# A change to a kernel

A Trainium2 kernel in raw Bass. Each change is traced through the code before it is run; then its result is given, and at the end why.

## The inputs

From the reference program:

~~~python
D_MODEL = 1024
BATCH = 1
SEQ = 256
DEPTH = 1
CHUNK = 64
D_MIX = D_MODEL
CONV_WIDTH = D_MIX // 2
CONV_GROUPS = 8
CONV_K = 3
HGRN_WIDTH = D_MIX - CONV_WIDTH
HGRN_HEADS = 4
HGRN_DK = HGRN_WIDTH // HGRN_HEADS
HGRN_DV = HGRN_WIDTH // HGRN_HEADS
N_PROJ_SLOTS = 7
PROJ_WIDTH = 3 * CONV_WIDTH + 4 * HGRN_WIDTH
MEM_LEN = 256
XATTN_HEADS = 4
XATTN_HEAD_DIM = D_MODEL // XATTN_HEADS
N_GROUPS = 4
EXPERTS_PER_GROUP = 4
N_EXPERTS = N_GROUPS * EXPERTS_PER_GROUP
TOPK_IN_GROUP = 2
D_EXPERT = D_MODEL // 2
EPS = 1e-6
D_RNN = 1344
LRU_BLOCKS = 4
LRU_BLOCK_W = D_RNN // LRU_BLOCKS
CONV_W = 4
LRU_C = 8.0
N_HEADS = 16
HEAD_DIM = 64
N_KV_GROUPS = 4
HEADS_PER_GROUP = N_HEADS // N_KV_GROUPS
CMP_BLOCK = 32
CMP_STRIDE = 16
SEL_BLOCK = 64
N_SELECT = 16
WINDOW = 512
PHI_HIDDEN = 256
Q_BLOCK = 32
SEL_FORCED = 1e4
NEG_INF = -1e30
REL_BUCKETS = 32
REL_MAX_DIST = 128
D_FF = 4 * D_MODEL
NORM_EPS = 1e-6
Q_W = N_HEADS * HEAD_DIM
KV_W = N_KV_GROUPS * HEAD_DIM
def setup_inputs(seed=0):
    out = dict(first_inputs(seed))
    for name, value in second_inputs(seed + 1).items():
        if name != "x":
            out[name + "_2"] = value
    return out
def setup_inputs(seed=0):
    import zlib
    import numpy as np
    out = dict(_drawn_inputs(seed))
    spreads = {}
    factors = {'hgrn_norm': 3.069,
     'xattn_norm': 8.0,
     'mem_norm': 8.0,
     'b_group': 59.445,
     'b_expert': 24.98,
     'gate_a_b_2': 8.0,
     'gate_x_b_2': 5.295,
     'phi_k_pe_2': 8.0,
     'phi_v_pe_2': 3.624,
     'q_norm_2': 8.0,
     'kc_norm_2': 8.0,
     'ks_norm_2': 8.0,
     'kw_norm_2': 8.0,
     'ffn_norm': 5.204}
    for name, (base, spread) in spreads.items():
        noise = np.random.default_rng([zlib.crc32(name.encode()), seed]).standard_normal(out[name].shape)
        drawn = base * np.exp(spread * noise) if base else spread * noise
        out[name] = __import__('jax').numpy.asarray(drawn.astype(out[name].dtype))
    for name, factor in factors.items():
        out[name] = (out[name] * factor).astype(out[name].dtype)
    return out
~~~

## The kernel

This version passes the check below. Parts that the changes do not touch are left out, as marked.

~~~python
from contextlib import ExitStack
import numpy as np
import concourse.bass as bass
from concourse import mybir
F32 = mybir.dt.float32
F32R = mybir.dt.float32r
ALU = mybir.AluOpType
ACT = mybir.ActivationFunctionType
AX = mybir.AxisListType
EPS = 1e-6
SLOT = 2048
RING = 4
HIGH = 3
# ... lines 14 to 20 stand in the diff
PAIRED = (4, 5, 10)
MIXED = 10
TILES_OF = ((0, 1), (0, 1), (0, 1), (1,), (2,), (2,), (3,), (3,), (3,), (4,), (4,), (4,), (4,))
FIRST_STEP = {0: 0, 1: 0, 2: 4, 3: 6, 4: 9}
LAST_STEP = {0: 2, 1: 3, 2: 5, 3: 10, 4: 12}
SCATTERED_IN = {4: 0, 5: 1, 7: 2, 12: 3}
TURNED_IN = {2: 2, 4: 3, 7: 4}
SLOTS_OF = (slice(512, 640), slice(384, 512), slice(0, 128), slice(256, 384), slice(128, 256))
HIDDEN = [(x, t) for x in range(STEPS) for t in TILES_OF[x]]
PARTS = len(HIDDEN)
def parts_of(x):
    return [(y, t) for y, (x_, t) in enumerate(HIDDEN) if x_ == x]
def hidden_lows(y):
    return sum(x not in PAIRED for x, _ in HIDDEN[:y + 1])
def step_of(part):
    return HIDDEN[part][0]
def units_of(name, x):
    first = 2 * sum(len(LOADED[x_]) for x_ in range(x))
    n = len(LOADED[x])
    return [((name, first + n * u + a), *LOADED[x][a], u) for u in range(2) for a in range(n)]
SOURCE = {key: (place, position, u) for name in ("gate", "up", "down") for x in range(STEPS) for key, place, position, u in units_of(name, x)}
WHOLE = {key for name in ("gate", "up", "down") for x in PAIRED for key, _, _, _ in units_of(name, x)} | {("w1", j) for j in range(4)}
MIX_OUT = (2, 3, 0, 1)
def unit_plan():
    p = []
    def add(name, js, parts=128, n=2048):
        for j in js:
            p.append(((name, j), parts, n))
    for t in ("hf", "hq", "hi", "k", "v", "hg", "cc", "cx", "cb"):
        add(t, range(4 if t in ("k", "v") else 2))
    add("out", MIX_OUT)
    for t in ("q", "o"):
        add(t, range(4))
    for x in range(STEPS + 1):
        for name in ("gate", "up"):
            if x < STEPS:
                add(name, [key[1] for key, _, _, _ in units_of(name, x)])
        if x > 0:
            add("down", [key[1] for key, _, _, _ in units_of("down", x - 1)])
    for t in ("kcvc", "ksvs", "kwvw", "q2a", "q2b"):
        add(t, range(2))
    add("w1", range(2))
    add("ug", range(1), n=1792)
    add("w1", range(2, 4))
    add("ug", range(1, 6), n=1792)
    for name, j in ATT_FILL + RNN:
        parts, n = {"ur": (128, 1792), "lru": (112, 2016), "pa": (112, 1536)}.get(name, (128, 2048))
        add(name, [j], parts, n)
    add("out2", range(4))
    add("min", range(2))
    for j in range(1, 8):
        add("min", (2 * j, 2 * j + 1))
        add("mout", (2 * j - 2, 2 * j - 1))
    add("mout", (14, 15))
    return p
def stored():
    experts = [((t, 2 * e + u), 128, 2048) for e in range(16) for t in ("gate", "up", "down") for u in range(2)]
    return experts + [unit for unit in unit_plan() if unit[0][0] not in ("gate", "up", "down")]
CST = [("ident", 128), ("ones", 128), ("nh", 16), ("rev", 128), ("sel", 143), ("scan", 256), ("bdiag", 128),
       ("rowm", 2), ("eight", 8)]
CROSS_N = 128
CST_FIRST = 272
MOE_CST = [("slots", 512), ("iota64", 128), ("tri", 128), ("gid", 4), ("rgid", 4), ("seg", 50), ("ids", 16), ("tie", 16),
# ... lines 84 to 111 left out
n_sq n_rs n_dg n_ev n_mu n_hi n_lo sw_hi sw sv_d sv_a sp ev_a ev_d x_add xf x4
# ... lines 113 to 127 left out
def build(nc, x, mem, cst, sml, bcon, fng, moe, weights, table, out):
# ... lines 129 to 139 left out
    slots, before = [], []
# ... lines 141 to 150 left out
    with ExitStack() as ctx:
# ... lines 152 to 171 left out
        X = place(2048).re("p (i f) -> p i f", i=2).f
# ... lines 173 to 179 left out
        banks = [ctx.enter_context(nc.psum_tensor(f"bank{i}", [128, 512], F32)) for i in range(8)]
# ... lines 181 to 252 left out
        PA = room2(2 * 128 * TILES).re("p (i s) -> p i s", i=2)
# ... lines 254 to 256 left out
        PTR = [room2(256).re("p (i t) -> p i t", i=2) for _ in range(4)]
        CW = [room(5) for _ in range(TILES)]
# ... lines 259 to 286 left out
        YE, YEH = (room2(1024).re("p (h f) -> p h f", h=2) for _ in range(2))
# ... lines 288 to 362 left out
        def added(call, a):
            return 4 * call + ORDER.index(a) + 1
        FINAL = [(a, slice((a % 2) * 512, (a % 2) * 512 + 512)) for a in range(3)] + [(3, slice(512, 768)), (3, slice(768, 1024))]
        bank_at, full = {}, {}
# ... lines 367 to 391 left out
        def _(e):
# ... lines 393 to 395 left out
            begun, ended = set(), set()
            def let_go():
                begun.difference_update(ended)
                ended.clear()
            def take(key):
                order = [b for b in rotation[0]]
                while order[rotation[1] % len(order)] in begun:
                    rotation[1] += 1
                b = order[rotation[1] % len(order)]
                rotation[1] += 1
                bank_at[key] = b
                if b in freed:
                    e.wait_ge(s[freed[b][0]], freed[b][1])
                return b
# ... lines 410 to 429 left out
            def turn_added(q, call, a):
                e.wait_ge(s["x_add"], added(call, a))
# ... lines 432 to 479 left out
            def proj_t(name, j, c, nk, M, src, evac):
# ... lines 481 to 483 left out
                if c == 0:
                    b = take(key)
                    begun.add(b)
# ... lines 487 to 493 left out
                if c == 1:
                    m.then_inc(s["w_used"], 1)
                    ended.add(b)
                    freed[b] = (evac, READ_AT[key] if evac in ("ev_a", "ev_d") else j + 1)
            def proj_r(name, j0, u, i, src):
# ... lines 499 to 503 left out
                if u == 0:
                    begun.add(take((name, j0, i)))
# ... lines 506 to 515 left out
                if u == 1:
                    ended.add(b)
                    freed[b] = ("ev_a", READ_AT[name, j0 + i])
            def logits(a):
# ... lines 520 to 523 left out
                begun.add(b)
# ... lines 525 to 529 left out
                if hf == 1:
                    full["rl", i] = done(m)
                    ended.add(b)
# ... lines 533 to 543 left out
            def add_back(call, keys, lhs, q=None):
                bs = [take(("add", call, a)) for a in range(4)]
                nk = 2 * len(keys)
                for ui, key in enumerate(keys):
# ... lines 548 to 550 left out
                    for a in ORDER:
# ... lines 552 to 560 left out
                        if ui == len(keys) - 1 and q is not None and a in (2, 1):
                            turn_added(q, call, 2 - a if a == 2 else 2)
                for a in range(4):
                    freed[bs[a]] = ("x_add", added(call, a))
                if q is not None:
# ... lines 566 to 603 left out
            def cross_blocks(width):
# ... lines 605 to 615 left out
                if width == 16:
                    begun.update(take(("cr", i)) for i in range(2))
# ... lines 618 to 630 left out
                if width == 64:
                    for i in range(2):
                        ended.add(bank_at["cr", i])
# ... lines 634 to 706 left out
            def scores(h):
                b = take(("xs", h))
# ... lines 709 to 713 left out
                full["xs", h] = done(m)
# ... lines 715 to 755 left out
            def in_bank(key, evac, release):
                b = take(key)
                begun.add(b)
# ... lines 759 to 780 left out
            def gather():
                e.wait_ge(s["xn_l"], 2)
                e.wait_ge(s["pa"], 1)
                for c in range(8):
# ... lines 785 to 787 left out
                    for i in range(2):
                        for src in (XMH, XM):
                            m = e.matmul(banks[b][:, :], src.r[:, i, 128 * c:128 * c + 128], PA.r[:, i, 128:640], start=i == 0 and src is XMH, stop=i == 1 and src is XM)
                    full["xg", c] = done(m)
                    freed[b] = ("xg_l", c + 1)
            def gather_pairs():
                e.wait_ge(s["pa"], 2)
                for half in range(2):
                    b = take(("xg4", half))
                    for k in range(4):
                        c = 4 * half + k
                        for i in range(2):
                            for src in (XMH, XM):
                                m = e.matmul(banks[b][:, 128 * k:128 * k + 128], src.r[:, i, 128 * c:128 * c + 128], PA.r[:, i, 0:128],
                                             start=i == 0 and src is XMH, stop=i == 1 and src is XM)
                    full["xg4", half] = done(m)
                    freed[b] = ("xg_f", half + 1)
            def tile_in(name, x):
# ... lines 806 to 842 left out
                ended.update(bs)
# ... lines 844 to 850 left out
                    full["th", y] = done(m)
                    freed[b] = ("ht_h", y + 1) if x in PAIRED else ("ht_l", hidden_lows(y))
            def tile_out(x, between=None):
                parts, units = parts_of(x), units_of("down", x)
                for y, t in parts:
                    if x == FIRST_STEP[t]:
                        for a in range(2):
                            in_bank(("dn", t, a), "y_l", 2 * t + a + 1)
                    if x not in PAIRED:
                        e.wait_ge(s["ht_l"], hidden_lows(y))
                    else:
                        e.wait_ge(s["ht_h"], y + 1)
                for u in range(2):
                    if x not in PAIRED:
                        n = at[units[u][0]]
                        e.wait_ge(s["w_lo"], number[n] + 1)
                        wh, wl = high_of(n).re("p (k f) -> p k f", k=2), slot_of(n).re("p (k f) -> p k f", k=2)
                        for y, t in parts:
                            last_of_all = y == parts[-1][0]
                            for a in range(2):
                                f = slice(a * 512, (a + 1) * 512)
                                for kk in range(2):
                                    k = 2 * u + kk
                                    m = mm3(banks[bank_at["dn", t, a]][:, :], HTH[y % 2][:, k, :], HT_[y % 2][:, k, :], wh[:, kk, f], wl[:, kk, f],
                                            x == FIRST_STEP[t] and k == 0, x in (LAST_STEP[t], MIXED - 2) and k == 3)
                                if x == LAST_STEP[t] and u == 1 and not (a == 1 and last_of_all):
                                    full["dn", t, a] = done(m)
                        m.then_inc(s["w_used"], 1)
                    else:
                        (y, t), = parts
                        into = (3, 4) if x == MIXED else (t, t)
                        ns = [at[key] for key, _, _, half in units if half == u]
                        for n in ns:
                            e.wait_ge(*landed(n))
                        ws = [slot_of(n).f.rearrange("p (k f) -> p k f", k=2) for n in ns]
                        for a in range(2):
                            f = slice(a * 512, (a + 1) * 512)
                            for kk in range(2):
                                k = 2 * u + kk
                                for half in range(2):
                                    d = slice(64 * half, 64 * half + 64)
                                    m = e.matmul(banks[bank_at["dn", into[half], a]][d, :], HT_[y % 2].f[:, k, d], ws[half][:, kk, f],
                                                 start=x == FIRST_STEP[into[half]] and k == 0, stop=x == LAST_STEP[into[half]] and k == 3,
                                                 skip_group_check=True)
                                    if a == 1 and kk == 1:
                                        m.then_inc(s["w_used"], 1)
                            if x == LAST_STEP[into[0]] and u == 1 and a == 0:
                                full["dn", into[0], a] = done(m)
                    if u == 0 and between is not None:
                        between()
            def turn_tile(t):
                sl = SLOTS_OF[t]
                b = take(("pt", t))
                for i in range(2):
                    e.transpose(banks[b][:, i * 128:(i + 1) * 128], PA.r[:, i, sl].bitcast(F32), ident)
                for i in range(2):
                    m = e.matmul(banks[b][:, 256:261], PA.r[:, i, sl].bitcast(F32), O5[:, i, :], start=i == 0, stop=i == 1)
                full["pt", t] = done(m)
                freed[b] = ("pt", t + 1)
            def scatter(t):
                ended.update(bank_at["dn", t, a] for a in range(2))
                let_go()
# ... lines 913 to 924 stand in the diff
            keep_busy("logits", 3)
            counts()
            ranks()
            keep_busy("ranks", 2)
            gather()
            gather_pairs()
            tile_in("gate", 0)
            e.wait_ge(s["cmb"], 1)
            turn_tile(0)
            turn_tile(1)
            tile_in("up", 0)
            for x in range(1, STEPS):
                tile_in("gate", x)
                turn_hidden(x - 1)
                if x in SCATTERED_IN:
                    scatter(SCATTERED_IN[x])
                tile_in("up", x)
                if x in TURNED_IN:
                    turn_tile(TURNED_IN[x])
                tile_out(x - 1, None if x < STEPS - 1 else lambda: turn_hidden(STEPS - 1))
            tile_out(STEPS - 1)
            scatter(TILES - 1)
            turn_added(4, OUT2 - 1, 0)
            turn_added(4, OUT2 - 1, 2)
            turn_added(4, OUT2 - 1, 1)
            turn_added(4, OUT2 - 1, 3)
            XRR = (XR, XRH)
            proj_turned("kcvc", 4, XRR, "ev_d")
            for c in range(2):
                proj_t("kcvc", 1, c, 8, 128, XRR, "ev_d")
            for name in ("ksvs", "kwvw", "q2a", "q2b"):
                if name == "kwvw":
                    b = take("bi")
                    e.wait_ge(s["l_b"], 16)
                    full["bi"] = done(e.matmul(banks[b][0:16, :], S("rel")[0:32, :], PCC[0:32, 0:512], start=True, stop=True))
                    freed[b] = ("bi_t", 1)
                if name == "q2a":
                    wait_turn(5)
                for u in range(2):
                    for i in range(2):
                        proj_r(name, 0, u, i, XTT if name in ("q2a", "q2b") else XRR)
                    if name == "ksvs" and u == 0:
                        scale_row(4)
                        scale_row(5)
            hidden_kv = take(("w1", 0))
            begun.add(hidden_kv)
            def half_kv(u):
                if u == 0:
                    e.wait_ge(s["bl"], 2)
                for p in range(2):
                    e.wait_ge(*landed(at["w1", 2 * u + p]))
                ws = [slot_of(at["w1", 2 * u + p]).f.rearrange("p (i f) -> p i f", i=8) for p in range(2)]
                for ii in range(8):
                    i = 8 * u + ii
                    for p in range(2):
                        m = e.matmul(banks[hidden_kv][64 * p:64 * p + 60, 0:256], BL[p].f[:, i, :, :].rearrange("p g c -> p (g c)"), ws[p][:, ii, :],
                                     start=i == 0, stop=i == 15, skip_group_check=True)
                        if ii == 7:
                            m.then_inc(s["w_used"], 1)
            half_kv(0)
            b = take("gn")
            for k in range(8):
# ... lines 987 to 992 left out
            ended.add(hidden_kv)
# ... lines 994 to 1143 left out
            def lru(bk):
# ... lines 1145 to 1149 left out
                for x_ in range(2):
                    for c0, cn in ((0, 2), (2, 1)):
# ... lines 1152 to 1157 left out
                        begun.add(b)
                        ended.add(b)
# ... lines 1160 to 1192 left out
            add_back(OUT2, [("out2", j) for j in range(4)], m_lhs, 6)
# ... lines 1194 to 1227 left out
        def _(e):
# ... lines 1229 to 1256 left out
            def high_and_square(q, r, call):
                _, _, _, dst, dst_high, _ = TURNS[q]
                for n in range(2):
                    for a in ORDER[2 * n:2 * n + 2]:
                        e.wait_ge(s["x_add"], added(call, a))
# ... lines 1262 to 1380 left out
            fill_mix(8)
            high_of_half(0)
            high_of_half(1)
            for f in range(9, 17):
                fill_mix(f)
            for j in MIX_OUT:
                ahead(("out", j))
            high_and_square(2, 2, 0)
            e.dma_start(MOE, moe).then_inc(s["l_g"], 16)
            def weights_of(h):
                e.wait_ge(s["xs_mx"], h + 1)
                for i in range(2):
                    a = 2 * h + i
                    m = e.activation(PX[:, a, :], banks[bank_at["xs", h]][:, i * 256:(i + 1) * 256], ACT.Exp, scale=xsc[:, i:i + 1],
                                     bias=xmx[:, a:a + 1], accum_out=xsm[:, a:a + 1])
                m.then_inc(s["xs_e"], 1)
            def turned_shares(h):
                e.wait_ge(s["pe_done"], full["xt", h])
                e.activation(PT[:, :, h, :], banks[bank_at["xt", h]][:, :].rearrange("p (m t) -> p m t", m=2), ACT.Copy).then_inc(s["xt_a"], 1)
            for j in range(3):
                ahead(("q", j))
                copy_out(("q", j), QX[pair(j)])
            ahead(("q", 3))
            weights_of(0)
            copy_out(("q", 3), QX[pair(3)])
            weights_of(1)
            turned_shares(0)
            weights_of(2)
            weights_of(3)
            turned_shares(2)
            for h in range(4):
                e.wait_ge(s["pe_done"], full["xo", h])
                e.activation(OT[pair(h)].f, banks[bank_at["xo", h]][:, :].rearrange("p (c t) -> p c t", c=2), ACT.Copy).then_inc(s["xo_c"], 1)
                e.wait_ge(s["xo_c"], h + 1)
                e.activation(OTH[pair(h)].r, OT[pair(h)].f, ACT.Copy).then_inc(s["xo_h"], 1)
            for j in range(2):
                ahead(("o", j))
            def rows_high(a):
                f = (slice(None), a // 2, slice(512 * (a % 2), 512 * (a % 2) + 512))
                e.activation(XMH.r[f], X[f], ACT.Copy).then_inc(s["xn_h"], 1)
            for a in (0, 2):
                e.wait_ge(s["x_add"], added(1, a))
                square(3, X, a)
                rows_high(a)
            e.wait_ge(s["x_add"], added(1, 1))
            square(3, X, 1)
            e.wait_ge(s["pe_done"], full["turn", 3, 1])
            e.activation(XT[tile_cut(1, 0)].f, banks[bank_at["turn", 3, 1]][:, :].rearrange("p (j t) -> p j t", j=4), ACT.Copy).then_inc(s["n_ea"], 1)
            e.wait_ge(s["x_add"], added(1, 3))
            square(3, X, 3)
            rows_high(1)
            rows_high(3)
            e.dma_start(FB, fng).then_inc(s["l_f"], 16)
            def gathered(c):
                e.wait_ge(s["pe_done"], full["xg", c])
                e.activation(XGH.r[:, c, :], banks[bank_at["xg", c]][:, :], ACT.Copy, scale=S("g_ffn")[:, c:c + 1]).then_inc(s["xg_h"], 1)
            def hidden_high(x):
                for y, _ in parts_of(x):
                    e.wait_ge(s["pe_done"], full["th", y])
                    if y >= 2:
                        wait_unit(units_of("down", step_of(y - 2))[-1][0])
                    dst = HT_[y % 2].f if x in PAIRED else HTH[y % 2].r
                    e.activation(dst, banks[bank_at["th", y]][:, :].rearrange("p (c s) -> p c s", c=4), ACT.Copy).then_inc(s["ht_h"], 1)
            def outcome_high(t):
                if t:
                    e.wait_ge(s["pe_done"], full["add", 1 + t, 3])
                for h in range(2):
                    if ("dn", t, h) in full:
                        e.wait_ge(s["pe_done"], full["dn", t, h])
                    else:
                        wait_unit(units_of("down", LAST_STEP[t])[-1][0])
                    e.activation(YEH.r[:, h, :], banks[bank_at["dn", t, h]][:, :], ACT.Copy).then_inc(s["y_h"], 1)
            def gates(x):
                for y, t in parts_of(x):
                    if ("gate", y) in full:
                        e.wait_ge(s["pe_done"], full["gate", y])
                    else:
                        wait_unit(units_of("gate", x)[-1][0])
                    e.wait_ge(s["pt"], t + 1)
                    if y >= 2:
                        e.wait_ge(s["ev_d"], READ_AT["hid", y - 2])
                    read_out(("silu", y), e.activation(HG[y % 2], banks[bank_at["gate", y]][:, :], ACT.Silu,
                                                       scale=CWM[:, 1:2] if x == MIXED else CW[t][:, 4:5]))
            def first_gate_high(part):
                n, f = at["gate", 0], slice(1024 * part, 1024 * part + 1024)
                if part == 0:
                    e.wait_ge(s["w_used"], split_unit[number[n] - HIGH] + 1)
                    e.wait_ge(s["g_w"], 16)
                else:
                    e.wait_ge(*landed(n))
                e.activation(high_of(n)[:, f].r, slot_of(n)[:, f].f, ACT.Copy).then_inc(s["w_hi0" if part == 0 else "w_hi"], 1)
            for c in range(4):
                gathered(c)
            first_gate_high(0)
            gathered(4)
            first_gate_high(1)
            for c in range(5, 8):
                gathered(c)
            high(at["gate", 1])
            e.wait_ge(s["sv_d"], 3)
            e.activation(GE4, GE4, ACT.Exp).then_inc(s["sv_a"], 1)
            e.wait_ge(s["sv_d"], 4)
            e.activation(s1[:, 3, :], s1[:, 3, :], ACT.Exp).then_inc(s["sv_a"], 1)
            for x_ in range(STEPS):
                for key, _, _, _ in units_of("gate", x_):
                    ahead(key)
                if x_ in SCATTERED_IN:
                    outcome_high(SCATTERED_IN[x_])
                gates(x_)
                if x_:
                    hidden_high(x_ - 1)
                for key, _, _, _ in units_of("up", x_):
                    ahead(key)
                for key, _, _, u in units_of("down", x_ - 1) if x_ else ():
                    if x_ == STEPS - 1 and u == 1:
                        hidden_high(x_)
                    ahead(key)
            for key, _, _, _ in units_of("down", STEPS - 1):
                ahead(key)
            outcome_high(TILES - 1)
            high_and_square(4, 4, OUT2 - 1)
            ahead(("kcvc", 0))
            for a in ORDER:
                e.wait_ge(s["xf"], ORDER.index(a) + 1)
                square(4, XF, a, 1)
            e.dma_start(PCC[0:32, 0:1024], bcon).then_inc(s["l_b"], 16)
            ahead(("kcvc", 1))
            ahead(("ksvs", 0))
            turn_high(5)
            ahead(("ksvs", 1))
            for name in ("ksvs", "kwvw", "q2a", "q2b"):
# ... lines 1512 to 1729 left out
            high_and_square(6, 5, OUT2)
# ... lines 1731 to 1754 left out
        def _(e):
# ... lines 1756 to 1829 left out
            def add_back(call, last, scale=None, quarters=ORDER):
                for a in quarters:
                    i, hf = a // 2, a % 2
                    xs, b = X[:, i, hf * 512:(hf + 1) * 512], bank_at["add", call, a]
# ... lines 1834 to 1837 left out
                    if call == OUT2:
                        e.wait_ge(s["x4"], a + 1)
                    elif call > 0:
                        e.wait_ge(s["x_add"], added(call - 1, a))
                    if scale is None:
                        m = e.tensor_tensor(xs, banks[b][:, :], xs, ALU.add)
                    else:
                        m = e.scalar_tensor_tensor(out=xs, in0=banks[b][:, :], scalar=scale(i), in1=xs, op0=ALU.mult, op1=ALU.add)
                    m.then_inc(s["x_add"], 1)
# ... lines 1847 to 2074 left out
            def most(h):
                a = slice(2 * h, 2 * h + 2)
                e.wait_ge(s["pe_done"], full["xs", h])
                after(own(e.tensor_reduce(xmx[:, a], banks[bank_at["xs", h]][:, :].rearrange("p (i m) -> p i m", i=2), AX.X, ALU.max)))
# ... lines 2079 to 2155 left out
                after(own(e.tensor_tensor(s1[:, 7, :], s1[:, 4, :], s1[:, 3, :], ALU.mult)))
                after(own(e.tensor_tensor(SEC, SEC, s1[:, 7, :].unsqueeze(2).to_broadcast([128, 2, 16]), ALU.mult)))
                after(own(e.tensor_tensor(LEFT, LEFT, SEC, ALU.add)))
                after(own(e.tensor_tensor(by_group(LEFT), by_group(LEFT), oh.unsqueeze(3).to_broadcast([128, 2, 4, 4]), ALU.mult)))
                rank16 = RANK.rearrange("p g n -> p (g n)")
                after(own(e.tensor_tensor(HERE, rank16.unsqueeze(1).to_broadcast([128, 4, 16]), gid.unsqueeze(2).to_broadcast([128, 4, 16]), ALU.is_equal)))
                after(own(e.tensor_tensor(SHARE, LEFT.unsqueeze(2).to_broadcast([128, 2, 4, 16]), HERE.unsqueeze(1).to_broadcast([128, 2, 4, 16]), ALU.mult)))
                e.tensor_reduce(O5[:, :, 0:4], SHARE, AX.X, ALU.add).then_inc(s["cmb"], 1)
            def sort_groups():
                e.wait_ge(s["pe_done"], full["cnt"])
                after(own(e.scalar_tensor_tensor(out=SIZE, in0=banks[bank_at["cnt"]][:, 0:4], scalar=4.0, in1=rgid, op0=ALU.mult, op1=ALU.add)))
                after(own(e.tensor_tensor(PAIRS, SIZE.unsqueeze(2).to_broadcast([128, 4, 4]), SIZE.unsqueeze(1).to_broadcast([128, 4, 4]), ALU.is_lt)))
                return own(e.tensor_reduce(PLACE, PAIRS, AX.X, ALU.add))
            def sort_experts():
                e.wait_ge(s["pe_done"], full["cnt16"])
                cnt = banks[bank_at["cnt16"]][:, 0:16].rearrange("p (g n) -> p g n", g=4)
                after(own(e.scalar_tensor_tensor(out=KEY, in0=cnt, scalar=4.0, in1=tie.rearrange("p (g n) -> p g n", g=4), op0=ALU.mult, op1=ALU.add)))
                after(own(e.tensor_tensor(LOWER, KEY.unsqueeze(3).to_broadcast([128, 4, 4, 4]), KEY.unsqueeze(2).to_broadcast([128, 4, 4, 4]), ALU.is_lt)))
                after(own(e.tensor_reduce(RANK, LOWER, AX.X, ALU.add)))
                after(own(e.scalar_tensor_tensor(out=ONLY, in0=RANK.rearrange("p g n -> p (g n)").unsqueeze(1).to_broadcast([128, 2, 16]), scalar=3.0, in1=CHO,
                                                 op0=ALU.is_equal, op1=ALU.mult)))
                after(own(e.tensor_reduce(FB8[:, :, 0:4], by_group(ONLY), AX.X, ALU.add)))
                e.tensor_tensor(FB8[:, :, 4:8], oh, FB8[:, :, 0:4], ALU.subtract).then_inc(s["picks"], 1)
                after(own(e.scalar_tensor_tensor(out=NF, in0=RANK, scalar=3.0, in1=cnt, op0=ALU.is_equal, op1=ALU.mult)))
                after(own(e.tensor_reduce(FRONT, NF, AX.X, ALU.add)))
            def slots(placed):
                after(placed)
                e.tensor_scalar(BASE8[:, 0:4], PLACE, -128.0, None, ALU.mult)
                after(own(e.scalar_tensor_tensor(out=BASE8[:, 4:8], in0=PLACE, scalar=-128.0, in1=FRONT, op0=ALU.mult, op1=ALU.add)))
                e.wait_ge(s["pe_done"], full["rk"])
                after(own(e.tensor_tensor(SLOT8, banks[bank_at["rk"]][:, 0:16].rearrange("p (i n) -> p i n", i=2),
                                          BASE8.unsqueeze(1).to_broadcast([128, 2, 8]), ALU.add)))
                after(own(e.tensor_tensor(SLOT8, SLOT8, FB8, ALU.mult)))
                after(own(e.tensor_reduce(s1[:, 5, :], SLOT8, AX.X, ALU.add)))
                for i in range(2):
                    m = e.tensor_scalar(PA.r[:, i, 128:640], slots_of, s1[:, 5, i:i + 1], None, ALU.is_equal)
                m.then_inc(s["pa"], 1)
            def expert_numbers():
                after(own(e.scalar_tensor_tensor(out=CODE.rearrange("p (g n) -> p g n", g=4), in0=PLACE.unsqueeze(2).to_broadcast([128, 4, 4]), scalar=4.0, in1=RANK,
                                                 op0=ALU.mult, op1=ALU.add)))
                after(own(e.tensor_tensor(EIDS, CODE.unsqueeze(1).to_broadcast([128, 16, 16]), ids.unsqueeze(2).to_broadcast([128, 16, 16]), ALU.is_equal)))
                after(own(e.tensor_tensor(EIDS, EIDS, ids.unsqueeze(1).to_broadcast([128, 16, 16]), ALU.mult)))
                after(own(e.tensor_reduce(EID16, EIDS, AX.X, ALU.add)))
                e.tensor_copy(eid[:, :], EID16).then_inc(s["og"], 1)
            def pair_slots():
                for i in range(2):
                    m = e.tensor_scalar(PA.r[:, i, 0:128], iota64, s1[:, 5, i:i + 1], None, ALU.is_equal)
                m.then_inc(s["pa"], 1)
            def first_gate_low(part):
                n, f = at["gate", 0], slice(1024 * part, 1024 * part + 1024)
                e.wait_ge(*((s["w_hi0"], 2) if part == 0 else (s["w_hi"], number[n] + 1)))
                e.tensor_tensor(slot_of(n)[:, f].r, slot_of(n)[:, f].f, high_of(n)[:, f].r.bitcast(F32), ALU.subtract).then_inc(s["w_lo0" if part == 0 else "w_lo"], 1)
            def gathered(c):
                e.wait_ge(s["xg_h"], c + 1)
                e.scalar_tensor_tensor(out=XGL.r[:, c, :], in0=banks[bank_at["xg", c]][:, :], scalar=S("g_ffn")[:, c:c + 1], in1=XGH.r[:, c, :].bitcast(F32),
                                       op0=ALU.mult, op1=ALU.subtract).then_inc(s["xg_l"], 1)
            def gathered_pairs(half):
                cs = slice(4 * half, 4 * half + 4)
                e.wait_ge(s["pe_done"], full["xg4", half])
                e.tensor_tensor(XG4[:, cs, :], banks[bank_at["xg4", half]][:, :].rearrange("p (c s) -> p c s", c=4)[:, :, 0:64],
                                S("g_ffn")[:, cs].unsqueeze(2).to_broadcast([128, 4, 64]), ALU.mult).then_inc(s["xg_f"], 1)
            def turned(t):
                b = bank_at["pt", t]
                e.wait_ge(s["pe_done"], full["pt", t])
                if t >= 4:
                    e.wait_ge(s["pe_done"], full["add", t - 2, 3])
                e.tensor_copy(PTR[t % 4].r, banks[b][:, 0:256].rearrange("p (i t) -> p i t", i=2))
                if t == 2:
                    for half in range(2):
                        d = slice(64 * half, 64 * half + 64)
                        e.tensor_copy(CWP[d, :], banks[b][d, 256 + half:260:2])
                if t >= 3:
                    d = slice(64 * (t - 3), 64 * (t - 3) + 64)
                    e.tensor_copy(CWM[d, :], banks[b][d, 259:261])
                e.tensor_copy(CW[t], banks[b][:, 256:261]).then_inc(s["pt"], 1)
            def hidden(x):
                for y, t in parts_of(x):
                    if ("up", y) in full:
                        e.wait_ge(s["pe_done"], full["up", y])
                    else:
                        wait_unit(units_of("up", x)[-1][0])
                    e.wait_ge(s["ev_a"], READ_AT["silu", y])
                    e.wait_ge(s["pt"], t + 1)
                    if y >= 2:
                        e.wait_ge(s["pe_done"], full["th", y - 2])
                    position = units_of("up", x)[0][2]
                    weight = CWM[:, 0:1] if x == MIXED else CWP[:, x - 4:x - 3] if x in PAIRED else CW[t][:, position:position + 1]
                    read_out(("hid", y), e.scalar_tensor_tensor(out=HD[y % 2], in0=banks[bank_at["up", y]][:, :], scalar=weight, in1=HG[y % 2],
                                                                op0=ALU.mult, op1=ALU.mult))
            def hidden_low(x):
                for y, _ in () if x in PAIRED else parts_of(x):
                    e.wait_ge(s["ht_h"], y + 1)
                    e.tensor_tensor(HT_[y % 2].r, banks[bank_at["th", y]][:, :].rearrange("p (c s) -> p c s", c=4), HTH[y % 2].r.bitcast(F32),
                                    ALU.subtract).then_inc(s["ht_l"], 1)
            def outcome_low(g):
                for h in range(2):
                    e.wait_ge(s["y_h"], 2 * g + h + 1)
                    e.tensor_tensor(YE.r[:, h, :], banks[bank_at["dn", g, h]][:, :], YEH.r[:, h, :].bitcast(F32), ALU.subtract).then_inc(s["y_l"], 1)
# ... lines 2254 to 2262 stand in the diff
                e.tensor_tensor(XM.r[f], X[f], XMH.r[f].bitcast(F32), ALU.subtract).then_inc(s["xn_l"], 1)
            def strips_out(i):
                e.wait_ge(s["pe_done"], full["rl", i])
                e.tensor_copy(LT[:, i * 128:(i + 1) * 128], banks[bank_at["rl", i]][:, 0:128]).then_inc(s["n_er"], 1)
            rows_low(0, 0)
            turned_rows(3)
            strips_out(0)
            e.memset(eq5[:, :, 0:1], 0.0)
            strips_out(1)
            e.wait_ge(s["l_g"], 16)
            route_group()
            route_experts()
            placed = sort_groups()
            sort_experts()
            slots(placed)
            rows_low(1, 2)
            expert_numbers()
            pair_slots()
            rows_low(2, 1)
            rows_low(3, 3)
            for c in range(4):
                gathered(c)
            first_gate_low(0)
            gathered(4)
            first_gate_low(1)
            for c in range(5, 8):
                gathered(c)
            route_gaps()
            low(at["gate", 1])
            for four in range(2):
                gathered_pairs(four)
            route_weights()
            for x in range(STEPS):
                t = SCATTERED_IN.get(x)
                keys = [key for name in ("gate", "up") for key, _, _, _ in units_of(name, x)]
                mid = len(keys) // 2
                for key in keys[:mid - 1]:
                    ahead(key)
                if t is not None:
                    outcome_low(t)
                ahead(keys[mid - 1])
                if x == 0:
                    turned(0)
                    turned(1)
                else:
# ... lines 2308 to 2314 stand in the diff
                    turned(TURNED_IN[x])
                if x == 1:
                    for a, cols in enumerate((slice(128, 192), slice(64, 128))):
                        e.tensor_tensor(XG2[:, :, a, :], XGH.r[:, :, cols].bitcast(F32), XGL.r[:, :, cols].bitcast(F32), ALU.add).then_inc(s["xg_f"], 1)
# ... lines 2319 to 2331 stand in the diff
                ahead(key)
            outcome_low(TILES - 1)
            last = TILES - 1
            spread(last, ORDER[0:2])
            spread_gain(4, 0)
            spread(last, ORDER[2:3])
            spread_gain(4, 2)
            spread(last, ORDER[3:4])
            turn_low(4, 0)
            turn_low(4, 1)
            spread_gain(4, 1)
            spread_gain(4, 3)
            turn_low(4, 2)
            turn_low(4, 3)
            ahead(downs[-1])
            e.wait_ge(s["l_f"], 16)
            for a in range(4):
                spread_gain(5, a)
            ahead(("kcvc", 0))
            for a in ORDER:
                xf = XF[:, a // 2, (a % 2) * 512:(a % 2 + 1) * 512]
                e.wait_ge(s["x_add"], added(OUT2 - 1, a))
                e.tensor_tensor(xf, X[:, a // 2, (a % 2) * 512:(a % 2 + 1) * 512], FB[:, (a % 2) * 512:(a % 2 + 1) * 512], ALU.mult).then_inc(s["xf"], 1)
            def scaled_unit(p):
                wait_unit(("kcvc", p))
                o = KDD[:, 512 * p:512 * p + 512].rearrange("p (j t) -> p j t", j=2)
                read_out(("kcvc", p), e.tensor_tensor(o, banks[bank_at["kcvc", p]][:, :].rearrange("p (j t) -> p j t", j=2),
                                                      SCR.unsqueeze(1).to_broadcast([128, 2, 256]), ALU.mult))
            def blocks(p):
                e.wait_ge(s["ev_d"], READ_AT["kcvc", p])
                o = KDD[:, 512 * p:512 * p + 512].rearrange("p (j t) -> p j t", j=2)
                for g in range(4):
                    for par in range(2):
                        lo, hi = 64 * (g % 2), 64 * par
                        src, dst = o[lo:lo + 64, g // 2, :], BL[p].f[hi:hi + 64, :, g, :]
                        for half in range(2):
                            w = src[:, 16 * half:16 * half + 240].rearrange("p (c i) -> p i c", i=16)
                            i8 = slice(8 * half, 8 * half + 8)
                            m = e.tensor_tensor(dst[:, i8, :], w[:, 1 - par:16:2, :], pe_[hi:hi + 64, p, i8].unsqueeze(2).to_broadcast([64, 8, 15]), ALU.add)
                m.then_inc(s["bl"], 1)
            for q in (4, 5):
                for i in range(2):
                    diagonal(q, i)
            ahead(("kcvc", 1))
            e.wait_ge(s["pe_done"], full["row", 4])
            e.tensor_copy(rcol, banks[bank_at["row", 4]][:, 256:258])
            after(own(e.tensor_copy(SCR, banks[bank_at["row", 4]][:, 0:256])))
            scaled_unit(0)
            scaled_unit(1)
            ahead(("ksvs", 0))
            normalise(5)
            ahead(("ksvs", 1))
            e.wait_ge(s["l_b"], 16)
            e.wait_ge(s["pe_done"], full["bi"])
            e.tensor_tensor(PCC[0:16, 1024:1536], banks[bank_at["bi"]][0:16, :], PCC[0:16, 512:1024], ALU.add).then_inc(s["bi_t"], 1)
            ahead(("kwvw", 0))
            blocks(0)
            for name in ("kwvw", "q2a", "q2b"):
                if name != "kwvw":
                    ahead((name, 0))
                ahead((name, 1))
                if name == "q2a":
# ... lines 2394 to 2576 left out
            add_and_take(OUT2, ("out2", 3), 6, lambda i: 0.5)
# ... lines 2578 to 2594 left out
            for a, f in FINAL:
                i = a // 2
                xs = X[:, i, f]
# ... lines 2598 to 2601 left out
                e.wait_ge(s["x_add"], added(OUT2, a))
                e.wait_ge(s["n_rs"], SCALES[5] + i + 1)
                e.scalar_tensor_tensor(out=xs, in0=banks[bank_at["acc", a]][:, f.start % 512:(f.stop - 1) % 512 + 1], scalar=rows[5][i][5], in1=xs, op0=ALU.mult,
# ... lines 2605 to 2693 left out
        def _(e):
# ... lines 2695 to 2697 left out
            for n, (key, parts, w) in enumerate(plan):
# ... lines 2699 to 2703 left out
                if before[n] is not None:
# ... lines 2705 to 2858 left out
~~~

## The check

Each version is built for the chip and then run in the instruction-level simulator with its race detector on. The run must end, and the outputs must be finite and agree with the reference within bounds. A version can fail by a data race, a semaphore race, a deadlock, NaN or inf, wrong values, a read of memory that it has not written, or a refusal by the build. The simulator fills memory that was never written with NaN and refuses most reads of bytes that still belong to an earlier tile. The race detector takes semaphore waits and drains, with what follows from them, as order. Queue order serves between TensorE's matmuls and transposes, except in the row-tile case below; on another engine it does not order a compute instruction's write after an earlier compute instruction's read, whatever the distance. It also counts as data races, when nothing orders them, two engines on one PSUM bank and 32-partition quadrant, reads included; two matmuls from different row tiles of one tiling mode into one bank and quadrant; and two Pool instructions in which different Q7 cores both read or both write the same 16 partitions, the cores being counted from each operand's start partition. A wait on an engine's compute instruction covers its earlier compute instructions. Most reads of SBUF or PSUM bytes last written under another tensor's name are refused, padding included.

## Change 1, to the kernel above

~~~diff
--- before.py
+++ after.py
@@ -14,7 +14,8 @@
 ATT_FILL = [("ur", 0), ("ur", 1), ("ga", 0), ("ur", 2), ("ur", 3), ("ga", 1), ("ur", 4), ("ur", 5), ("ga", 2), ("ga", 3)]
 RNN = ([(t, j) for j in range(4) for t in ("lru", "gb")] + [("pb", j) for j in range(4)] + [("pa", j) for j in range(8)])
 TILES = 5
-OUT2 = 2 + TILES
+JOINED = TILES - 2
+OUT2 = 1 + TILES
 STEPS = 13
 LOADED = (((0, 0),), ((0, 1),), ((0, 2),), ((0, 3),), ((3, 0), (3, 1)), ((3, 2), (3, 3)), ((1, 0),), ((1, 1),), ((1, 2),),
           ((2, 0),), ((1, 3), (2, 3)), ((2, 1),), ((2, 2),))
@@ -913,12 +914,17 @@
                 for h in range(2):
                     for i in range(2):
                         a = 2 * i + h
-                        b = take(("add", 2 + t, a))
+                        b = take(("add", 2 + t, a)) if t <= JOINED else bank_at["add", 2 + JOINED, a]
                         e.wait_ge(s["pt"], t + 1)
                         e.wait_ge(s["y_l"], 2 * t + h + 1)
-                        e.matmul(banks[b][:, :], PTR[t % 4].r[:, i, :], YEH.r[:, h, :], start=True, stop=False)
-                        full["add", 2 + t, a] = done(e.matmul(banks[b][:, :], PTR[t % 4].r[:, i, :], YE.r[:, h, :], start=False, stop=True))
-                        freed[b] = ("x_add", added(2 + t, a))
+                        e.matmul(banks[b][:, :], PTR[t % 4].r[:, i, :], YEH.r[:, h, :], start=t <= JOINED, stop=False)
+                        full["add", 2 + min(t, JOINED), a] = done(e.matmul(banks[b][:, :], PTR[t % 4].r[:, i, :], YE.r[:, h, :], start=False, stop=t != JOINED))
+                        if t == JOINED:
+                            begun.add(b)
+                        else:
+                            freed[b] = ("x_add", added(2 + min(t, JOINED), a))
+                        if t > JOINED:
+                            ended.add(b)
             for a in ORDER[1:]:
                 logits(a)
             logit_rows()
@@ -2254,9 +2260,9 @@
             def spread(g, quarters):
                 for a in quarters:
                     xs = X[:, a // 2, (a % 2) * 512:(a % 2 + 1) * 512]
-                    e.wait_ge(s["pe_done"], full["add", 2 + g, a])
-                    e.wait_ge(s["x_add"], added(1 + g, a))
-                    e.tensor_tensor(xs, banks[bank_at["add", 2 + g, a]][:, :], xs, ALU.add).then_inc(s["x_add"], 1)
+                    e.wait_ge(s["pe_done"], full["add", 2 + min(g, JOINED), a])
+                    e.wait_ge(s["x_add"], added(1 + min(g, JOINED), a))
+                    e.tensor_tensor(xs, banks[bank_at["add", 2 + min(g, JOINED), a]][:, :], xs, ALU.add).then_inc(s["x_add"], 1)
             def rows_low(n, a):
                 f = (slice(None), a // 2, slice(512 * (a % 2), 512 * (a % 2) + 512))
                 e.wait_ge(s["xn_h"], n + 1)
@@ -2308,7 +2314,7 @@
                     hidden_low(x - 1)
                 for key in keys[mid:]:
                     ahead(key)
-                if t is not None:
+                if t is not None and t < JOINED:
                     spread(t, ORDER[0:2])
                 hidden(x)
                 if x in TURNED_IN:
@@ -2319,13 +2325,13 @@
                 downs = [key for key, _, _, _ in units_of("down", x - 1)] if x else []
                 for key in downs[:len(downs) // 2]:
                     ahead(key)
-                if t is not None:
+                if t is not None and t < JOINED:
                     spread(t, ORDER[2:3])
                 if x == STEPS - 1:
                     hidden_low(x)
                 for key in downs[len(downs) // 2:]:
                     ahead(key)
-                if t is not None:
+                if t is not None and t < JOINED:
                     spread(t, ORDER[3:4])
             downs = [key for key, _, _, _ in units_of("down", STEPS - 1)]
             for key in downs[:-1]:
~~~

### Trace

1. The diff, hunk by hunk.
- Constants: adds `JOINED = 3` and drops `OUT2` from 7 to 6.
- `scatter(t)` on TensorE: tile 4 reuses the banks of `("add", 5, a)`. The start and stop flags change, the key of `full` becomes `2 + min(t, JOINED)`, and `begun`, `ended` and `freed` are handled differently for tiles 3 and 4.
- `spread(g, ...)` on VectorE: the indices of `full` and `bank_at` are clamped at call 5, that of `added` at call 4.
- Three guards in the x loop: `t is not None and t < JOINED`, so tile 3 has no spread of its own.

2. Call numbers and `x_add`. `added(call, a)` is `4 * call + ORDER.index(a) + 1`.
- Calls 0 and 1 give 8 increments, and the spreads of tiles 0, 1 and 2 are calls 2, 3 and 4, reaching 20.
- Tile 3 sits at x = 12, where `t < JOINED` is 3 < 3 and therefore false, so no spread runs.
- `spread(last, ...)` with last = 4 is call 5. It waits for `added(4, a)`, 17 to 20, and raises `x_add` to 24.
- `OUT2 - 1` is 5, so `turn_added(4, OUT2 - 1, a)`, `high_and_square(4, 4, OUT2 - 1)` and the `xf` wait all ask for 21 to 24. The later `add_back(OUT2, ...)` is call 6. The numbering is consistent in the printed lines.

3. The accumulation on PSUM.
- For tile 3 each quarter's first matmul has `start=True`, because `t <= JOINED`. Three more matmuls without start follow: YE of tile 3, then YEH and YE of tile 4.
- Each quarter has its own whole bank, so a `start` on another quarter does not clear its bits.
- The PSUM page says a matmul without the first flag adds where the bit is set, and tile 3's first matmul set it on all 512 columns. Could another user take the bank in between? `begun.add(b)` at t = 3 closes that, because `take` steps over banks in `begun`. The sum is right, provided the matmuls run.

4. Does `take` still find a bank while four are held?
- Before the scatter at x = 12 the two banks of `("dn", 4, a)` are already begun, from `FIRST_STEP[4] = 9`. `scatter(3)` lets go of the two `("dn", 3, a)` banks.
- After it six banks are held, and `tile_in("up", 12)` and `turn_hidden(12)` need up to two more. Eight banks exist, but the contents of `rotation[0]` and the head of `tile_in` are left out. This cannot be settled here, so no finding is drawn from it.

5. Who else reads the keys of `full` whose value changed? Before the change `full["add", 5, a]` came from `scatter(3)` and `full["add", 6, a]` from `scatter(4)`. Now `scatter(3)` writes `full["add", 5, a]`, and `scatter(4)` writes the same key again with a later count, since 2 + min(4, 3) = 5. The final value is that of tile 4.
The TensorE function fills `full` and `bank_at`, and the ScalarE and VectorE functions look them up. They already need entries from the end of the TensorE stream, such as `full["row", 4]`, so they see the dictionary after all scatters.

6. Reads of the key on VectorE.
- `spread(4, ...)` reads `full["add", 5, a]`, tile 4's last matmul on that quarter, which is the wanted moment.
- `turned(4)` reads `full["add", t - 2, 3]`, which is `full["add", 2, 3]` from `scatter(0)`. That one is unaffected.

7. Reads on ScalarE, in `outcome_high(t)`, which the diff leaves alone: `if t: e.wait_ge(s["pe_done"], full["add", 1 + t, 3])`.
- t = 1 reads `full["add", 2, 3]`, from `scatter(0)`.
- t = 2 reads `full["add", 3, 3]`, from `scatter(1)`.
- t = 3 reads `full["add", 4, 3]`, from `scatter(2)`.
- t = 4 reads `full["add", 5, 3]`. The wait guards YEH against `scatter(3)`'s reads, but the value is now the completion of `scatter(4)`'s last matmul, because the loop order h = 0, 1 and i = 0, 1 gives a = 0, 2, 1, 3.

8. Can that wait be met? Follow the last tile.
- ScalarE, `outcome_high(4)`: it stands at the wait before either activation that raises `y_h` to 9 and 10. Tiles 0 to 3 have given 8.
- VectorE, `outcome_low(4)`: `e.wait_ge(s["y_h"], 2 * g + h + 1)` asks for 9 at h = 0, so `y_l` stays at 8.
- TensorE, `scatter(4)`: the first quarter has `e.wait_ge(s["y_l"], 2 * t + h + 1)`, which asks for 9, before its first matmul. The matmul at a = 3 is further on and asks for 10.
The ring is ScalarE on TensorE's a = 3 matmul, TensorE on `y_l` 9, VectorE on `y_h` 9, and back to ScalarE.

9. Could another increment free the ring?
- `y_h` is raised only in `outcome_high` and `y_l` only in `outcome_low` in the printed lines.
- `pe_done` is raised through `done(m)`. TensorE issues in program order, so no later `done` comes before the stuck wait at `scatter(4)`, and the required count is that of a matmul behind it. Nothing earlier can stand in for it.

10. Is something else met first? Until x = 12 the waits hold the old relations. With no spread for tile 3, no printed wait before the last tile asks `x_add` for more than 20. `in_bank(("dn", 4, a))` waits on `y_l` at x = 9 with old values. The overwrite of YEH by tile 4 never happens, so no race arises there.

11. Weighing. The accumulation, the banks and the numbering look sound in the printed lines. The overwritten `full["add", 5, 3]` makes ScalarE wait for a matmul that depends on that very engine's next activations. This holds on every schedule. If `take` should run out of banks while building, that too would be a hang. The forecast is a deadlock at the last expert tile.

Verdict before the run: it deadlocks (chance of passing: 3 in 100).

### Result

The version deadlocked.

~~~text
DeadlockException: Deadlock detected!
simulate(): machine quiescent with 14 timeline(s) still parked — deadlock:
  Core 0: ACT waits for PE, PE waits for DVE, DVE waits for ACT.
  Core 0: ACT is stuck at I-8247 (EventSemaphore, just before kernel.py:1458): s_pe_done (Sem126) is 122 and must be >= 126. PE I-3557 (Matmult, kernel.py:921) would add 1, but comes 1 instruction after I-3556, where PE is stuck; 134 more instructions would add to it.
  Core 0: PE is stuck at I-3556 (Matmult, kernel.py:920): s_y_l (Sem198) is 8 and must be >= 9. DVE I-9941 (TensorTensor, kernel.py:2259) would add 1, but DVE is stuck at it; 1 more instruction would add to it.
  Core 0: DVE is stuck at I-9941 (TensorTensor, kernel.py:2259): s_y_h (Sem197) i
~~~

## Trying a fix

Steps 7 and 8 found it: ACT's need of `pe_done` 126 against 122 is the overwritten `full["add", 5, 3]`; PE wants `y_l` 9 and DVE wants `y_h`, its numbers cut. ACT needs scatter 3's count under an own key; 6 would likely collide with `add_back(OUT2, ...)`.

~~~diff
--- before.py
+++ after.py
@@ -919,5 +919,5 @@
                         e.wait_ge(s["y_l"], 2 * t + h + 1)
                         e.matmul(banks[b][:, :], PTR[t % 4].r[:, i, :], YEH.r[:, h, :], start=t <= JOINED, stop=False)
-                        full["add", 2 + min(t, JOINED), a] = done(e.matmul(banks[b][:, :], PTR[t % 4].r[:, i, :], YE.r[:, h, :], start=False, stop=t != JOINED))
+                        full["add", 2 + min(t, JOINED), a] = full["scattered", t, a] = done(e.matmul(banks[b][:, :], PTR[t % 4].r[:, i, :], YE.r[:, h, :], start=False, stop=t != JOINED))
                         if t == JOINED:
                             begun.add(b)
@@ -1450,5 +1450,5 @@
             def outcome_high(t):
                 if t:
-                    e.wait_ge(s["pe_done"], full["add", 1 + t, 3])
+                    e.wait_ge(s["pe_done"], full["scattered", t - 1, 3])
                 for h in range(2):
                     if ("dn", t, h) in full:
~~~

`outcome_high(4)` now waits for the last matmul of `scatter(3)`, which needs neither `y_h` nor `y_l` from tile 4, so `y_h`, `y_l` and the last scatter can follow. That matmul also covers the earlier reads of YEH and YE. `spread(4, ...)` keeps the later count. The remaining risk is a fault behind the deadlock: a left-out wait that rests on the old call numbers, or the four held banks. The build finished, which speaks against running out of banks. Chance of passing: 88 in 100.

The patched version passed the check.

The run confirms that the joined sum of tiles 3 and 4 in the four quarters, the held banks and the new call numbers work once the deadlock is gone; the patched version was not run on a chip. The patch cures the fault: `outcome_high` again waits for `scatter(t - 1)`, and no part of the change is given up. The collision feared for key 6 rests on left-out lines. The printed lines show no other place to mend.

## Why change 1 failed

The rule that decides comes from the code and the message: a wait may not ask for an instruction that itself depends on something the waiting engine does only after that wait. Before the change each scatter had a key of its own, so `full["add", 1 + t, 3]` always meant `scatter(t - 1)`. The Trainium skill's page on debugging hangs lists an unsatisfiable set of waits as a cause. These are real semaphore waits on three engines, so a chip would hang as well (not run).

The trace in hindsight. The forecast of a deadlock was right, and steps 7 and 8 decided it. Step 4 rested on left-out lines, the contents of `rotation[0]` and the head of `tile_in`; the build got past `take`, and the patched version passed, so that doubt is settled. Step 9's reading of `done(m)` and step 10's remark on `in_bank` also rested on partly unseen bodies. Read as a wait for the count passed to `in_bank`, step 10's remark is wrong: for tile 4 that count is 9 and 10, which VectorE reaches only after reading those two banks, so it can only mark their later release. The sum over tiles 3 and 4 that step 3 found sound stands in the patched version.

To carry over. When a change merges two steps under one recorded key, look up every wait that reads the key and check whether it meant the first step or the last. A guard on buffer reuse that picks up the later count can wait on work fed by its own engine.
